# A change to a kernel

A Trainium2 kernel in raw Bass. Each change is traced through the code before it is run; then its result is given, and at the end why.

## The inputs

From the reference program:

~~~python
D_MODEL = 2048
BATCH = 1
SEQ = 256
DEPTH = 1
CHUNK = 64
Q_BLOCK = 128
ROPE_THETA = 500000.0
EPS = 1e-6
NEG_INF = -1e30
N_BRANCHES = 2
MLA_HEADS = 8
MLA_NOPE = 128
MLA_ROPE = 64
MLA_V = 128
MLA_Q_RANK = 512
MLA_KV_RANK = 256
DSA_HEADS = 8
DSA_KV_HEADS = 2
DSA_GROUP = DSA_HEADS // DSA_KV_HEADS
DSA_HEAD_DIM = 128
DSA_ROT = DSA_HEAD_DIM // 4
IDX_HEADS = 16
IDX_DIM = 64
IDX_ROT = IDX_DIM // 4
DSA_TOPK_MAX = 256
PEER_HEADS = 8
PEER_N_KEYS = 128
PEER_N_EXPERTS = PEER_N_KEYS * PEER_N_KEYS
PEER_KEY_DIM = 128
PEER_TOPK = 16
PEER_TOKEN_BLOCK = 128
IN_SIZES = (
    MLA_Q_RANK,
    MLA_KV_RANK,
    MLA_ROPE,
    DSA_HEADS * DSA_HEAD_DIM,
    DSA_KV_HEADS * DSA_HEAD_DIM,
    DSA_KV_HEADS * DSA_HEAD_DIM,
    IDX_HEADS * IDX_DIM,
    IDX_DIM,
    IDX_HEADS,
    N_BRANCHES * D_MODEL,
)
IN_WIDTH = sum(IN_SIZES)
D_MIX = D_MODEL
MLSTM_WIDTH = D_MIX // 2
MLSTM_HEADS = 4
MLSTM_HEAD_DIM = MLSTM_WIDTH // MLSTM_HEADS
MLSTM_CHUNK = 128
CONV_WIDTH = 4
def setup_inputs(seed=0):
    out = dict(first_inputs(seed))
    for name, value in second_inputs(seed + 1).items():
        if name != "x":
            out[name + "_2"] = value
    return out
def setup_inputs(seed=0):
    import zlib
    import numpy as np
    out = dict(_drawn_inputs(seed))
    spreads = {}
    factors = {}
    for name, (base, spread) in spreads.items():
        noise = np.random.default_rng([zlib.crc32(name.encode()), seed]).standard_normal(out[name].shape)
        drawn = base * np.exp(spread * noise) if base else spread * noise
        out[name] = __import__('jax').numpy.asarray(drawn.astype(out[name].dtype))
    for name, factor in factors.items():
        out[name] = (out[name] * factor).astype(out[name].dtype)
    return out
~~~

## The kernel

This version passes the check below. Parts that the changes do not touch are left out, as marked.

~~~python
import math
from contextlib import ExitStack
import numpy as np
import concourse.bass as bass
from concourse import mybir
F32 = mybir.dt.float32
F32R = mybir.dt.float32r
I32 = mybir.dt.int32
U32 = mybir.dt.uint32
ALU = mybir.AluOpType
ACT = mybir.ActivationFunctionType
AX = mybir.AxisListType
P = 128
# ... lines 14 to 21 left out
HOT_DVE, HOT_PE, HOT_ACT, GROUPS = 57, 58, 60, 64
# ... lines 23 to 44 left out
def rope_and_masks():
    def rot(block, half):
        m = np.zeros((P, P), np.float32)
        for b in range(0, P, block):
            for i in range(half):
                m[b + half + i, b + i] = -1.0
                m[b + i, b + half + i] = 1.0
# ... lines 52 to 61 left out
    for kind, (block, rotated) in enumerate([(64, 64), (128, 32), (64, 16)]):
        half = rotated // 2
        inv = (np.float32(ROPE_THETA) ** (-(np.arange(half, dtype=np.float32) * 2.0) / np.float32(rotated))).astype(np.float32)
        for p in range(P):
            if p % block < rotated:
                freq[p, kind] = inv[(p % block) % half]
# ... lines 68 to 72 left out
def build_two_blocks(nc, a):
    base, evac = tile_bases()
    nstage = dict(STAGES)
    with ExitStack() as ctx:
        def sb(name, shape, dt=F32):
            return ctx.enter_context(nc.sbuf_tensor("sb_" + name, shape, dt))
        def sem(name):
            return ctx.enter_context(nc.semaphore(name))
        act_hl = sb("act_hl", [P, KT, 2 * T], F32R)
        w_hi = sb("w_hi", [P, 4, 512], F32R)
        w_lo = sb("w_lo", [P, 4, 512], F32R)
        raw = sb("raw", [P, 4, 1024])
        work = sb("work", [P, 128, T])
        consts = sb("consts", [P, 3, P])
        cols = sb("cols", [P, a["cols"].shape[1]])
        slots = sb("slots", [P, 3, T])
        scratch = sb("scratch", [P, 8, T])
        psum = ctx.enter_context(nc.psum_tensor("psum", [P, 8, 512], F32))
        ident, iota, ones = consts[:, 0, :], consts[:, 1, :], consts[:, 2, :]
        x_mid = nc.dram_tensor("x_mid", [P, KT, T], F32, kind="Internal").ap()
        acts_mid = nc.dram_tensor("acts_mid", [P, P, T], F32, kind="Internal").ap()
        def rows(lo, hi):
            return work[:, lo:hi, :]
        def flat(lo, hi):
            return work[:, lo:hi, :].rearrange("p r c -> p (r c)")
        c_mix, c_qn, c_kvn, c_ffn, c_fin, c_freq = (
            cols[:, lo:hi] for lo, hi in ((0, 16), (16, 20), (20, 22), (22, 38), (38, 54), (54, 57)))
        (c_n1, c_mlstm, c_n2, c_fin2, c_bias, c_half_pi, c_pair, c_eight, c_d) = (
            cols[:, lo:hi] for lo, hi in ((57, 73), (73, 81), (81, 97), (97, 113), (113, 114), (114, 115), (115, 117), (117, 125), (125, 133)))
        c_conv = cols[:, 133:197].rearrange("p (k j) -> p k j", j=4)
# ... lines 103 to 109 stand in the diff
        w_uk = flat(84, 92).rearrange("p (k n) -> p k n", k=2)
        w_uv = flat(92, 100).rearrange("p (k n) -> p k n", k=2)
        q_nope, q_rope, k_nope = rows(100, 108), rows(108, 112), rows(112, 120)
        v_row = flat(120, 128).rearrange("p (t n) -> p t n", t=QT)
        low_sq = rows(100, 106)
        pos_i, pos_f, turns = rows(100, 101), rows(101, 102), rows(102, 105)
        rope_s, rope_c = slots[:, :, :], scratch[:, 3:6, :]
        mats = flat(9, 15)[:, 0:11 * P].rearrange("p (m c) -> p m c", c=P)
        k_pe, ik = rows(25, 27), rows(17, 19)
        mask = rows(19, 21)
        dv_row = rows(21, 23)
        select = rows(23, 25)
        rot_tmp = rows(15, 17)
        s_sb = flat(95, 100)[:, 0:9 * P].rearrange("p (b n) -> p b n", b=3)
        p_t = flat(92, 95).rearrange("p (b n) -> p b n", b=2)
        iw_row = flat(31, 32)[:, 0:32].rearrange("p (t h) -> p t h", t=QT)
        small, soft_c = flat(31, 32)[:, 64:80], flat(31, 32)[:, 80:96].rearrange("p (b n t) -> p b n t", b=2, t=QT)
        relu = flat(92, 100)
        o_heads = rows(60, 76)
        gates, merged, x1 = [rows(76, 92), rows(0, 16)], rows(0, 16), rows(32, 48)
        h_ffn = rows(48, 64)
        peer_keys1 = rows(16, 24)
        peer_q = rows(64, 80)
        route_out = flat(80, 83).rearrange("p (t j s) -> p t j s", t=QT, j=3)
        ch_i = flat(83, 84)[:, 0:128].bitcast(U32).rearrange("p (h k) -> p h k", k=PEER_K)
        ch_b = flat(83, 84)[:, 128:256].bitcast(U32).rearrange("p (h k) -> p h k", k=PEER_K)
        key_scores = [flat(lo, lo + 8).rearrange("p (g n) -> p g n", n=NKEYS) for lo in (84, 116)]
        key_work = flat(92, 100).rearrange("p (g n) -> p g n", n=NKEYS)
        cand, cand_work = rows(100, 108), rows(108, 116)
        eq = flat(64, 72).rearrange("p (h k a) -> p h k a", h=PEER_HEADS, k=PEER_K)
# ... lines 140 to 147 left out
        gate_e = work[:, :, :]
# ... lines 149 to 176 left out
        x_rot, s_rot = rows(16, 18), rows(28, 32)
        y_cos, y_sin = rows(20, 24), rows(24, 28)
        glu_raw = flat(94, 95).rearrange("p (j n) -> p j n", n=32)
        glu_w = [flat(82, 86).rearrange("p (j n) -> p j n", n=P), flat(86, 90).rearrange("p (j n) -> p j n", n=P)]
        y_g = z_u
        peer_keys2 = flat(16, 17).rearrange("p (q n) -> p q n", q=2)
        x_loaded = [sem(f"x_loaded{c}") for c in range(4)]
        consts_loaded, small_loaded = sem("consts_loaded"), sem("small_loaded")
        keys_clear, keys_loaded = sem("keys_clear"), sem("keys_loaded")
        gates_ready, gated, merged_ready = sem("gates_ready"), sem("gated"), sem("merged_ready")
        pos_loaded = sem("pos_loaded")
        raw_loaded = [sem(f"raw_loaded{j}") for j in range(4)]
        hi_ready, lo_ready = sem("hi_ready"), sem("lo_ready")
        quarter_used = sem("quarter_used")
        tile_out = sem("tile_out")
        sq_ready, sum_ready, mean_ready, root_ready = sem("sq_ready"), sem("sum_ready"), sem("mean_ready"), sem("root_ready")
        act_ready = sem("act_ready")
        dve_step = sem("dve_step")
        norm_ready = sem("norm_ready")
        up_done, up_out = sem("up_done"), sem("up_out")
        angle_ready, sin_ready = sem("angle_ready"), sem("sin_ready")
        rot_done, rot_used = sem("rot_done"), sem("rot_used")
        turn_done, turn_out = sem("turn_done"), sem("turn_out")
        dots_done, relu_done, dots_used = sem("dots_done"), sem("relu_done"), sem("dots_used")
        s_done, s_shifted, p_exp, p_ready = sem("s_done"), sem("s_shifted"), sem("p_exp"), sem("p_ready")
        pt_done, pt_ready, o_done, o_ready = sem("pt_done"), sem("pt_ready"), sem("o_done"), sem("o_ready")
        x_again = sem("x_again")
        x_kept = sem("x_kept")
        out_stored = sem("out_stored")
        scores_done, scores_out, route_done = sem("scores_done"), sem("scores_out"), sem("route_done")
# ... lines 207 to 212 stand in the diff
        acts_loaded = [sem(f"acts_loaded{j}") for j in range(2)]
        c_hi, c_lo = sem("c_hi"), sem("c_lo")
        block_in, conv_done = sem("block_in"), sem("conv_done")
        masks_loaded, s5_loaded, glu_loaded = sem("masks_loaded"), sem("s5_loaded"), sem("glu_loaded")
        qk_ready, o_gate_ready = sem("qk_ready"), sem("o_gate_ready")
        vt_done, vt_out = sem("vt_done"), sem("vt_out")
        gate_bias, gt_done = sem("gate_bias"), sem("gt_done")
        ml_in, ml_out = sem("ml_in"), sem("ml_out")
        lf_ready, cum_done = sem("lf_ready"), sem("cum_done")
        diag_ready, row_done = sem("diag_ready"), sem("row_done")
        decay_in, decay_ready = sem("decay_in"), sem("decay_ready")
        kt_done, kw_ready = sem("kt_done"), sem("kw_ready")
        st_done, st_out = sem("st_done"), sem("st_out")
        qk_done, pm_ready = sem("qk_done"), sem("pm_ready")
        pmt_done, pmt_ready = sem("pmt_done"), sem("pmt_ready")
        num_done, num_out, inter_done, inter_out = sem("num_done"), sem("num_out"), sem("inter_done"), sem("inter_out")
        hm_ready, hmt_done, hmt_out = sem("hm_ready"), sem("hmt_done"), sem("hmt_out")
        s5_in, s5_out = sem("s5_in"), sem("s5_out")
        blk_ready, bt_done, bt_out = sem("blk_ready"), sem("bt_done"), sem("bt_out")
        table_in, table_ready = sem("table_in"), sem("table_ready")
        xs_done, xs_used, s_ready = sem("xs_done"), sem("xs_used"), sem("s_ready")
        ys_in, ys_done, ys_out, y_gelu = sem("ys_in"), sem("ys_done"), sem("ys_out"), sem("y_gelu")
        glu_ready, glu_done, glu_sig, glu_out = sem("glu_ready"), sem("glu_done"), sem("glu_sig"), sem("glu_out")
        rots = [(proj[:, IQ + 2 * j:IQ + 2 * j + 2], 2) for j in range(4)] + [(2, 2), (3, 2)]
        rots += [(q_rope[:, 0:2], 0), (q_rope[:, 2:4], 0), (0, 0), (1, 0)]
        rots += [(proj[:, DQ + 2 * j:DQ + 2 * j + 2], 1) for j in range(4)] + [(proj[:, DK:DK + 2], 1)]
        N_IDX_ROT, N_MLA_ROT, N_ROT = 6, 10, 15
        ATTENTION_STEPS = 31
        def rots_of(step):
            return [2 * step, 2 * step + 1] if step < 3 else [step + 3] if step < 12 else []
# ... lines 243 to 245 left out
        def tiles(eng, first, last, body):
            turns = (last - first) // 2
            if turns > 0:
                with eng.Fori(0, turns) as turn:
                    body(turn * 2 + first, 0)
                    body(turn * 2 + (first + 1), 1)
            if (last - first) % 2:
                body(first + 2 * turns, 0)
        def bank_of(b, first, u):
            return (b + first + u) % 2
        def stops_of(between, hot, n):
            inner = set(between) | {n}
            if hot:
                inner |= {hot[0], hot[0] + 2, hot[0] + GROUPS}
            return sorted(inner)
        def group_of(hot, first, i):
            if hot and hot[0] <= first < hot[0] + GROUPS:
                return i - hot[0], first - hot[0] >= 2
            return None, False
        def experts(pe, blk, sum_squares, gemm, quarter):
            sum_squares({1: 3, 2: 6}[blk], rows(0, 16), 16)
            gemm(f"wq{blk}", acts={1: 4, 2: 7}[blk])
            pe.wait_ge(tile_out, evac[f"u{blk}"])
            pe.wait_ge(keys_loaded, {1: 32, 2: 48}[blk])
            u = 16 * (blk - 1)
            for t in range(QT):
                for h in range(PEER_HEADS):
                    if u >= 2:
                        pe.wait_ge(scores_out, u - 1)
                    if blk == 1:
                        mm = pe.matmul(psum[:, 2 + u % 2, 0:T], peer_q[:, h, t * P:t * P + P], peer_keys1[:, h, :],
                                       start=True, stop=True)
                    else:
                        for q in range(2):
                            mm = pe.matmul(psum[:, 2 + u % 2, q * P:q * P + P], peer_q[:, 2 * h + q, t * P:t * P + P],
                                           peer_keys2[:, q, :], start=True, stop=True)
                    mm.then_inc(scores_done, 1)
                    u += 1
            def turn_slots():
                pe.wait_ge(route_done, blk)
                for t in range(QT):
                    for j in range(3):
                        mm = pe.transpose(psum[:, 4 + t, j * P:j * P + P], route_out[:, t, j, :], ident)
                    mm.then_inc(slots_done, 1)
            h0 = GROUPS * (blk - 1)
# ... lines 291 to 304 stand in the diff
                for c in range(4):
                    pe.wait_ge(lo_ready, (i + b) * 4 + c + 1)
                    for t in range(QT):
                        ps = psum[:, 2 * c + t, :]
                        c_h, c_l = (act_hl[:, par, lo + t * P:lo + t * P + P] for lo in (0, T))
                        pe.matmul(ps, c_h, w_hi[:, c, :], start=first, stop=False, skip_group_check=True)
                        pe.matmul(ps, c_h, w_lo[:, c, :], start=False, stop=False, skip_group_check=True)
                        mm = pe.matmul(ps, c_l, w_hi[:, c, :], start=False, stop=False, skip_group_check=True)
                    mm.then_inc(quarter_used, 1)
            out_tile(0, 0, True)
            tiles(pe, 1, 128, lambda i, u: out_tile(i, (1 + u) % 2, False))
            for c in range(4):
                pe.wait_ge(ffn_out, 8 * (blk - 1) + 2 * c + 2)
                for kk in range(4):
                    for t in range(QT):
                        mm = pe.transpose(psum[:, 2 * c + kk // 2, (kk % 2) * T + t * P:(kk % 2) * T + t * P + P],
                                          ffn[:, t, c * 512 + kk * P:c * 512 + kk * P + P], ident)
                mm.then_inc(ffn_turned, 1)
        def act_experts(act, blk, root, begin, stage, plain, split):
            begin(f"wq{blk}")
            root({1: 3, 2: 6}[blk])
            if blk == 1:
                act.wait_ge(keys_clear, 1)
                act.dma_start(peer_keys1[0:64, :, 0:P], a["keys1"][0:64]).then_inc(keys_loaded, 16)
                act.dma_start(peer_keys1[64:P, :, P:T], a["keys1"][64:P]).then_inc(keys_loaded, 16)
            else:
                act.wait_ge(act_ready, 28)
                act.dma_start(peer_keys2, a["keys2"]).then_inc(keys_loaded, 16)
            stage(f"wq{blk}", plain(f"wq{blk}", peer_q), begun=True)
            u = 16 * (blk - 1)
            for t in range(QT):
                for h in range(PEER_HEADS):
                    act.wait_ge(scores_done, u + 1)
                    act.copy(key_scores[t][:, 2 * h:2 * h + 2, :], psum[:, 2 + u % 2, 0:T].rearrange("p (q n) -> p q n", q=2)).then_inc(scores_out, 1)
                    u += 1
            act.wait_ge(x_kept, {1: 16, 2: 48}[blk])
            def exponentials():
                act.wait_ge(gate_exp_in, QT * blk)
                act.activation(ch_e, ch_e, ACT.Exp).then_inc(gate_exp, 1)
            def keep_slots():
                for t in range(QT):
                    act.wait_ge(slots_done, QT * (blk - 1) + t + 1)
                    act.copy(slots[:, :, t * P:t * P + P], psum[:, 4 + t, 0:3 * P].rearrange("p (j s) -> p j s", j=3)).then_inc(slots_ready, 1)
            def gelu(i, par):
                act.wait_ge(quarter_used, (i + base[f"u{blk}"]) * 4 + 4)
                turn = i - (par if blk == 1 else 1 - par)
                if blk == 2 or not isinstance(i, int) or i >= 2:
                    act.wait_ge(acts_stored[par], turn * 8 + 1024 * (blk - 1))
                act.activation(acts_out[:, par, :], psum[:, par, 0:T], ACT.Gelu).then_inc(tile_out, 1)
# ... lines 354 to 360 stand in the diff
            act.wait_ge(tile_out, evac[f"u{blk}"] + 128)
            def high(i, u):
                par = (b + u) % 2
                act.wait_ge(quarter_used, i * 4 + (4 * b - 4))
                act.wait_ge(weighed, i + (128 * (blk - 1) + 1))
                act.copy(act_hl[:, u, 0:T], gate_e[:, i, :]).then_inc(c_hi, 1)
                split(i + b, par, True)
            if blk == 1:
                tiles(act, 0, 100, high)
                act_s5_loads(act)
                tiles(act, 100, 106, high)
                act_s5_decay(act)
                tiles(act, 106, 108, high)
                act_s5_turn(act)
                tiles(act, 108, 128, high)
            else:
                tiles(act, 0, 128, high)
            act.wait_ge(quarter_used, 4 * (b + 128))
            for c in range(4):
                for t in range(QT):
                    act.copy(ffn[:, t, c * 512:c * 512 + 512], psum[:, 2 * c + t, :]).then_inc(ffn_out, 1)
        def dve_experts(dve, blk, link, rms, split_act, low, stage):
            dve.wait_ge(tile_out, evac[f"wq{blk}"])
            rms({1: 3, 2: 6}[blk], x1, 16, D, {1: c_ffn, 2: c_n2}[blk], h_ffn, rows(0, 16), begun=f"wq{blk}")
            split_act(h_ffn, 4 * base[f"wq{blk}"], norm=True)
            stage(f"wq{blk}")
            def top16(v, i, s, w, groups):
                some = PEER_HEADS
                for lo in range(0, groups, some):
                    for g in range(lo, lo + some):
# ... lines 391 to 412 left out
            topf4 = top_f.rearrange("p (h q) k -> p h q k", q=2)
            cube = [P, PEER_HEADS, PEER_K, PEER_K]
            def choose():
                for t in range(QT):
                    if t == 0:
                        dve.wait_ge(scores_out, 16 * blk)
                    yield from top16(top_v, top_i, key_scores[t], key_work, 16)
                    link(dve.tensor_copy(top_f, top_i))
                    link(dve.tensor_tensor(cand.rearrange("p h (x y) -> p h x y", x=PEER_K), top4[:, :, 0, :].unsqueeze(3).broadcast_to(cube),
                                           top4[:, :, 1, :].unsqueeze(2).broadcast_to(cube), ALU.add))
                    yield
                    yield from top16(ch_v, ch_i, cand, cand_work, PEER_HEADS)
                    dve.tensor_tensor(ch_e[:, t], ch_v, ch_v[:, :, 0:1].broadcast_to([P, PEER_HEADS, PEER_K]), ALU.subtract).then_inc(gate_exp_in, 1)
                    dve.tensor_scalar(ch_b, ch_i, 15, None, ALU.bitwise_and)
                    link(dve.tensor_scalar(ch_i, ch_i, 4, None, ALU.logical_shift_right))
                    for q, place in enumerate((ch_i, ch_b)):
                        link(dve.tensor_copy(ch_f, place))
                        link(dve.tensor_tensor(eq, iota[:, 0:PEER_K].unsqueeze(1).unsqueeze(1).broadcast_to(cube),
                                               ch_f.unsqueeze(3).broadcast_to(cube), ALU.is_equal))
                        yield
                        link(dve.tensor_tensor(eq, eq, topf4[:, :, q, :].unsqueeze(2).broadcast_to(cube), ALU.mult))
                        yield
                        link(dve.tensor_reduce(route_out[:, t, 1 + q, :].rearrange("p (h k) -> p h k", k=PEER_K), eq, AX.X, ALU.add))
                        yield
            def finish_choice():
                dve.wait_ge(gate_exp, blk)
                link(dve.tensor_reduce(ch_s[:, :, 0:8], ch_e, AX.X, ALU.add))
                link(dve.reciprocal(ch_s[:, :, 8:16], ch_s[:, :, 0:8]))
                dve.tensor_tensor(route_out[:, :, 0, :].rearrange("p t (h k) -> p t h k", k=PEER_K), ch_e,
                                  ch_s[:, :, 8:16].unsqueeze(3).broadcast_to([P, QT, PEER_HEADS, PEER_K]), ALU.mult).then_inc(route_done, 1)
            h0 = GROUPS * (blk - 1)
# ... lines 444 to 458 stand in the diff
                dve.wait_ge(c_hi, i + (128 * (blk - 1) + 1))
                dve.tensor_tensor(act_hl[:, u, T:2 * T], gate_e[:, i, :], act_hl[:, u, 0:T].bitcast(F32), ALU.subtract).then_inc(c_lo, 1)
                low(i + b, (b + u) % 2)
            first = 0
            if blk == 1:
                tiles(dve, 0, 106, lows)
                first = 106
                for _ in dve_s5_inputs(dve, link):
                    lows(first, first % 2)
                    first += 1
            tiles(dve, first, 128, lambda i, u: lows(i, (first + u) % 2))
            dve.wait_ge(x_again, 32 * blk)
            def add_experts(some):
                c = some.start // 4
                dve.wait_ge(ffn_turned, 4 * (blk - 1) + c + 1)
                x2 = x_t[:, some].rearrange("p (b k) t -> p b (k t)", b=2)
                link(dve.tensor_tensor(x2, psum[:, 2 * c:2 * c + 2, :], x2, ALU.add))
            return add_experts
        def tv(n, k=1):
            return tiny[:, 8 * n:8 * (n + k)]
        g_row = tv(0, 2).rearrange("p (c g) -> p c g", c=QT)
        g_li, g_f = g_row[:, :, 0:4], g_row[:, :, 4:8]
        as_ch = lambda v: v.rearrange("p (c h) -> p c h", c=QT)
        soft, lf, cum, total, b_v = tv(2), tv(3), tv(4), tv(5), tv(6)
        d_max, m_int, m_t, neg_m = tv(7), tv(8), tv(9), tv(10)
        e_in = tv(11, 3)
        e_out = tv(14, 3)
        b_max, m_loc, m_new, w_k = tv(17)[:, 0:4], tv(17)[:, 4:8], tv(18)[:, 0:4], tv(18)[:, 4:8]
        den, r_den, ssq, ms, rt = tv(19), tv(20), tv(21), tv(22), tv(23)
        s_int = tv(24)
# ... lines 489 to 559 left out
        def act_mlstm(act):
            for m in range(8):
                act.wait_ge(vt_done, m + 1)
                act.copy(v_one[:, :, m // 2, (m % 2) * P:(m % 2) * P + P],
# ... lines 564 to 576 left out
            for g in range(8):
                act.wait_ge(st_done, g + 1)
                act.copy(state[:, g, :], psum[:, 2 + g % 2, 0:257]).then_inc(st_out, 1)
            for u in range(8):
# ... lines 581 to 583 left out
                act.copy(pt_m[:, u % 2, :], psum[:, 6 + u % 2, 0:P]).then_inc(pmt_ready, 1)
                act.wait_ge(num_done, u + 1)
                act.copy(nums[:, u, :], psum[:, 2 + u % 2, 0:257]).then_inc(num_out, 1)
            act.wait_ge(ml_in, 4)
            act.activation(rt, ms, ACT.Sqrt).then_inc(ml_out, 1)
        def dve_mlstm(dve, link):
            dve.wait_ge(tile_out, evac["out2"])
            dve.memset(v_one[:, :, :, 256:257], 1.0)
            dve.tensor_scalar(z_g[:, 0, :], z_g[:, 0, :], c_bias, None, ALU.add).then_inc(gate_bias, 1)
# ... lines 593 to 596 left out
            dve.tensor_scalar(soft, soft, 1.0, None, ALU.add).then_inc(ml_in, 1)
            dve.wait_ge(ml_out, 2)
            dve.scalar_tensor_tensor(as_ch(lf), g_f, 0.0, as_ch(soft), ALU.min, ALU.subtract).then_inc(lf_ready, 1)
            dve.wait_ge(cum_done, 1)
            link(dve.tensor_copy(cum_both, psum[:, 5, 0:16]))
            link(dve.tensor_tensor(as_ch(b_v), g_li, as_ch(cum), ALU.subtract))
# ... lines 603 to 606 left out
            for u in range(8):
                ins = dve.scalar_tensor_tensor(decay[:, u, :], psum[:, 6 + u // 4, (u % 4) * P:(u % 4) * P + P], cum[:, u:u + 1], causal,
                                               ALU.add, ALU.add)
            link(dve.tensor_reduce(b_max, psum[:, 6, :].rearrange("p (h n) -> p h n", n=P), AX.X, ALU.max))
            dve.tensor_reduce(d_max, decay, AX.X, ALU.max)
            link(dve.tensor_tensor(m_loc, total[:, 0:4], b_max, ALU.add))
            link(dve.tensor_tensor(m_new, total[:, 0:4], m_loc, ALU.max))
            dve.tensor_copy(m_int[:, 0:4], cum[:, 0:4])
            link(dve.tensor_tensor(m_int[:, 4:8], cum[:, 4:8], m_new, ALU.add))
            link(dve.tensor_tensor(m_t, m_int, d_max, ALU.max))
            dve.tensor_scalar(neg_m, m_t, -1.0, None, ALU.mult).then_inc(decay_in, 1)
            dve.tensor_tensor(e_in[:, 0:8], m_int, m_t, ALU.subtract)
            dve.tensor_scalar(e_in[:, 8:16], m_t, -1.0, None, ALU.mult)
            dve.tensor_tensor(e_in[:, 16:20], b_v[:, 0:4], b_max, ALU.subtract)
            dve.tensor_tensor(e_in[:, 20:24], m_loc, m_new, ALU.subtract).then_inc(ml_in, 1)
# ... lines 622 to 631 left out
            def add_inter(h):
                dve.wait_ge(inter_done, h + 1)
                dve.wait_ge(num_out, 5 + h)
                return dve.scalar_tensor_tensor(nums[:, 4 + h, :], psum[:, h % 2, 0:257], s_int[:, 4 + h:5 + h], nums[:, 4 + h, :],
                                                ALU.mult, ALU.add).then_inc(inter_out, 1)
# ... lines 637 to 651 left out
            link(dve.tensor_tensor(n256, n256, r_den.unsqueeze(2).broadcast_to([P, 8, 256]), ALU.mult))
            sq = nums_sq.rearrange("p (u n) -> p u n", u=8)
            link(dve.tensor_tensor(sq, n256, n256, ALU.mult))
            link(dve.tensor_reduce(ssq, sq, AX.X, ALU.add))
            dve.tensor_scalar(ms, ssq, 1.0 / MLSTM_DIM, EPS, ALU.mult, ALU.add).then_inc(ml_in, 1)
            dve.wait_ge(ml_out, 4)
            link(dve.reciprocal(r_den, rt))
            dve.tensor_tensor(n256, n256, r_den.unsqueeze(2).broadcast_to([P, 8, 256]), ALU.mult).then_inc(hm_ready, 1)
# ... lines 660 to 663 left out
        def pe_s5_inputs(pe):
            for part in range(2):
                pe.wait_ge(blk_ready, part + 1)
                for half in range(2):
                    for j in range(4):
                        k = 4 * half + j
                        mm = pe.transpose(psum[:, 3 + 2 * part + half, j * P:j * P + P], b_blk[part][:, k * P:k * P + P], ident)
# ... lines 671 to 722 left out
        def act_s5_inputs(act):
            for n in range(4):
                act.wait_ge(bt_done, n + 1)
                part, half = divmod(n, 2)
                act.copy(b_in[part][:, 4 * half:4 * half + 4, :].rearrange("p j s -> p (j s)"), psum[:, 3 + n, :]).then_inc(bt_out, 1)
# ... lines 728 to 750 left out
        def dve_s5_inputs(dve, link):
# ... lines 752 to 762 left out
            dve.tensor_scalar(cos, cos, -1.0, math.pi / 2, ALU.mult, ALU.add).then_inc(s5_in, 1)
# ... lines 764 to 767 left out
            dve.tensor_scalar(ar1, ar1, 1.0, None, ALU.subtract)
# ... lines 769 to 771 left out
            link(dve.tensor_tensor(d2, d2, t0, ALU.add))
            link(dve.reciprocal(d2, d2))
            for out, x, y, op in ((fr, ar1, ai, ALU.add), (fi, ai, ar1, ALU.subtract)):
# ... lines 775 to 781 left out
            wide = lambda v: v.unsqueeze(2).broadcast_to(g16)
            for out, x, y, op in ((b_bar[0], b_raw[0], b_raw[1], ALU.subtract), (b_bar[1], b_raw[1], b_raw[0], ALU.add)):
                dve.tensor_tensor(out, x, wide(fr), ALU.mult)
                link(dve.tensor_tensor(b_tmp, y, wide(fi), ALU.mult))
# ... lines 786 to 788 left out
            pair = c_pair.unsqueeze(1).unsqueeze(3).broadcast_to(blk4)
            def to_blocks(dst, src):
                dve.tensor_tensor(dst.rearrange("p (g q h) -> p g q h", q=2, h=16), src.unsqueeze(2).broadcast_to(blk4), pair,
# ... lines 792 to 805 left out
        def dve_s5(dve, link):
            mag, th = s5v[:, 4, :], s5v[:, 5, :]
            def y_leave(j):
                dve.wait_ge(ys_done, 4 * j + 4)
                dve.scalar_tensor_tensor(y_g[:, j, :], z_u[:, j, :], c_d[:, j:j + 1], psum[:, 4 + j % 2, 0:T], ALU.mult, ALU.add).then_inc(ys_out, 1)
            magic = 12582912.0
            def turns(j):
                if j:
                    dve.wait_ge(table_ready, j)
                for k in range(4):
                    speed = th[:, 4 * j + k:4 * j + k + 1]
                    dve.tensor_scalar(turn_t[:, k, 0:P], iota, speed, None, ALU.mult)
                    ins = dve.tensor_scalar(turn_t[:, k, P:T], iota, float(P), speed, ALU.add, ALU.mult)
                link(ins)
            def near(_):
                link(dve.tensor_scalar(near_t, turn_t, magic, None, ALU.add))
                link(dve.scalar_tensor_tensor(near_t, near_t, magic, turn_t, ALU.subtract, ALU.subtract))
                dve.scalar_tensor_tensor(turn_t, near_t, -1.0, near_t, ALU.mult, ALU.max).then_inc(table_in, 1)
            def follow(g):
# ... lines 825 to 828 left out
                cs, sn = (t[j % 2][:, i, :].unsqueeze(1).broadcast_to(two) for t in (cos_t, sin_t))
                m = mag[:, g:g + 1].broadcast_to([P, T])
# ... lines 831 to 835 left out
                dve.tensor_tensor(x_rot[:, 0, :], x_cos[:, 0, :], x_sin[:, 1, :], ALU.add)
                link(dve.tensor_tensor(x_rot[:, 1, :], x_cos[:, 1, :], x_sin[:, 0, :], ALU.subtract))
# ... lines 838 to 840 left out
                dve.tensor_tensor_scan(s_rot[:, b, :], m, x_rot[:, 0, :], 0.0, ALU.mult, ALU.add)
                dve.tensor_tensor_scan(s_rot[:, b + 1, :], m, x_rot[:, 1, :], 0.0, ALU.mult, ALU.add).then_inc(s_ready, 1)
                dve.wait_ge(s_ready, g + 1)
            def convolve(k):
# ... lines 845 to 847 left out
                for tap in (3, 2, 1, 0):
# ... lines 849 to 851 left out
                    else:
                        ins = dve.scalar_tensor_tensor(qk[:, k, lag:T], z_qk[:, k, 0:T - lag], w, qk[:, k, lag:T], ALU.mult, ALU.add)
# ... lines 854 to 875 left out
        def dve_glu(dve):
            eight = c_eight.unsqueeze(1).unsqueeze(3).broadcast_to([P, 8, 8, 16])
            dve.wait_ge(glu_loaded, 16)
            dve.wait_ge(ys_done, S5_TILES)
            for part in range(2):
                src = glu_raw[:, :, 16 * part:16 * part + 16].unsqueeze(2).broadcast_to([P, 8, 8, 16])
# ... lines 882 to 887 left out
        def _(sp):
# ... lines 889 to 897 left out
            def stream(stage, w, between={}, beside=None, apart=0):
# ... lines 899 to 917 left out
                for stop in sorted(between) + [nstage[stage]]:
                    tiles(sp, first, stop, lambda i, u: both(i, u, first))
# ... lines 920 to 974 left out
        def _(pe):
# ... lines 976 to 983 left out
            def gemm(stage, halves=1, steps_between=(), between={}, acts=0, hot=None):
# ... lines 985 to 1013 left out
                for stop in stops_of(between, hot, nstage[stage]):
                    tiles(pe, first, stop, lambda i, u: tile_and_group(i, u, first))
# ... lines 1016 to 1060 left out
            def rotate(j):
# ... lines 1062 to 1067 left out
                if isinstance(x, int):
# ... lines 1069 to 1073 left out
            def dots(batch):
                t, h0 = batch // 2, 8 * (batch % 2)
# ... lines 1076 to 1078 left out
                for n in range(8):
                    h = h0 + n
# ... lines 1081 to 1146 left out
        def _(act):
# ... lines 1148 to 1156 left out
            def split(T0, par, wait):
                for c in range(4):
# ... lines 1159 to 1163 left out
                    act.copy(w_hi[:, c, :], raw[:, 2 * par + c // 2, (c % 2) * 512:(c % 2) * 512 + 512]).then_inc(hi_ready, 1)
            def begin(name):
                split(base[name], base[name] % 2, base[name] > 0)
            def stage(name, leave=None, steps_between=(), between={}, begun=False, hot=None):
# ... lines 1168 to 1182 left out
                for stop in stops_of(between, hot, n):
                    tiles(act, first, stop, lambda i, u: body(i, u, first))
# ... lines 1185 to 1189 left out
            def plain(name, dst):
                b = base[name]
                def leave(i, par):
                    act.wait_ge(quarter_used, (i + b) * 4 + 4)
                    act.copy(dst[:, i, :], psum[:, par, 0:T]).then_inc(tile_out, 1)
# ... lines 1195 to 1206 left out
            for m in range(24):
                act.wait_ge(up_done, m + 1)
                bank = 3 + m % 2
                if m < 8:
                    act.copy(q_nope[:, m, :], psum[:, bank, 0:T]).then_inc(up_out, 1)
                elif m < 12:
                    act.copy(q_rope[:, m - 8, :], psum[:, bank, 0:T]).then_inc(up_out, 1)
                elif m < 20:
                    act.copy(k_nope[:, m - 12, :], psum[:, bank, 0:T]).then_inc(up_out, 1)
                else:
                    t, n = divmod(m - 20, 2)
                    act.copy(v_row[:, t, n * 512:n * 512 + 512], psum[:, bank, :]).then_inc(up_out, 1)
            for t in range(QT):
                act.wait_ge(turn_done, t + 1)
                act.copy(dv_row[:, t, :], psum[:, 7, 0:T])
# ... lines 1222 to 1236 left out
            def probs_leave(p):
# ... lines 1238 to 1241 left out
                act.copy(p_t[:, p % 2, :], psum[:, 4 + p % 2, 0:3 * P]).then_inc(pt_ready, 1)
            def values_leave(p):
                act.wait_ge(o_done, p + 1)
                act.copy(o_heads[:, p, :], psum[:, 6 + p % 2, 0:T]).then_inc(o_ready, 1)
# ... lines 1246 to 1248 left out
                        values_leave(p)
                    for p in in_step(step, 13, 16):
                        probs_leave(p)
                    for batch in in_step(step, 5, 4):
                        relus(batch)
                    for p in in_step(step, 10, 16):
                        exponentials1(p)
                    yield
            def gate_leave(i, par):
                act.wait_ge(quarter_used, (i + base["gates1"]) * 4 + 4)
                act.copy(gates[i // 16][:, i % 16, :], psum[:, par, 0:T]).then_inc(tile_out, 1)
            stage("gates1", gate_leave, steps_between=attend())
            act.wait_ge(tile_out, evac["branch1"])
            for g in gates:
                act.activation(g, g, ACT.Sigmoid).then_inc(gates_ready, 1)
            stage("branch1")
            stage("out1")
            act_experts(act, 1, root, begin, stage, plain, split)
            root(4)
            act.dma_start(flat(127, 128), a["tri"]).then_inc(masks_loaded, 16)
            act.dma_start(glu_raw, a["glu"]).then_inc(glu_loaded, 16)
            act_s5_inputs(act)
            begin("z2")
            root(5)
            stage("z2", plain("z2", z), steps_between=act_s5(act), begun=True)
            act_glu(act)
            act_mlstm(act)
            stage("out2")
            act_experts(act, 2, root, begin, stage, plain, split)
            root(7)
# ... lines 1279 to 1284 stand in the diff
                    e = gate_e[:, i, :]
                    pool.tensor_tensor(e, acts_in[:, slot, :], e, ALU.mult).then_inc(weighed, 1)
                tiles(pool, 0, 128, weigh)
                if blk == 0:
                    for g in range(S5_TILES):
                        j, i = divmod(g, 4)
                        cs, sn = (t[j % 2][:, i, :].unsqueeze(1).broadcast_to([P, 2, T]) for t in (cos_t, sin_t))
                        pool.wait_ge(s_ready, g + 1)
                        if g >= 2:
                            pool.wait_ge(ys_done, g - 1)
                        b = 2 * (g % 2)
                        pool.tensor_tensor(y_cos[:, b:b + 2, :], s_rot[:, b:b + 2, :], cs, ALU.mult)
                        pool.tensor_tensor(y_sin[:, b:b + 2, :], s_rot[:, b:b + 2, :], sn, ALU.mult).then_inc(ys_in, 1)
        @block.vector
        def _(dve):
            steps = [0]
            def link(ins):
                steps[0] += 1
                ins.then_inc(dve_step, 1)
                dve.wait_ge(dve_step, steps[0])
            def rms(n, src, nt, dim, gain, dst, scr, begun=None, before=None):
                for lo in range(0, nt, 4):
                    some = slice(lo, min(lo + 4, nt))
                    if n == 0:
                        dve.wait_ge(x_loaded[lo // 4], 16)
                    if before:
                        before(some)
                    dve.tensor_tensor(scr[:, some], src[:, some], src[:, some], ALU.mult).then_inc(sq_ready, 1)
                dve.wait_ge(sq_ready, SQ_BASE[n] + -(-nt // 4))
                link(dve.tensor_tensor(dst, src, gain.unsqueeze(2).broadcast_to([P, nt, T]), ALU.mult))
                if begun:
                    low(base[begun], base[begun] % 2)
                dve.wait_ge(sum_ready, n + 1)
                dve.tensor_scalar(stat[:, 0, :], psum[:, SQ_BANK[n], 0:T], 1.0 / dim, EPS, ALU.mult, ALU.add).then_inc(mean_ready, 1)
                dve.wait_ge(root_ready, n + 1)
                link(dve.reciprocal(stat[:, 2, :], stat[:, 1, :]))
            def scaled(dst):
                return dve.tensor_tensor(dst, dst, stat[:, 2, :].unsqueeze(1).broadcast_to([P, dst.shape[1], T]), ALU.mult)
            def split_act(src, used, norm=False, begun=None):
                if used:
                    dve.wait_ge(quarter_used, used)
                for c in range(4):
                    some = slice(4 * c, 4 * c + 4)
# ... lines 1328 to 1330 left out
                    dve.tensor_tensor(act_hl[:, some, T:2 * T], src[:, some], act_hl[:, some, 0:T].bitcast(F32), ALU.subtract).then_inc(act_ready, 1)
                    if begun and c == 0:
                        low(base[begun], base[begun] % 2)
            def low(T0, par):
                for c in range(4):
                    dve.wait_ge(hi_ready, T0 * 4 + (c + 1))
                    dve.tensor_tensor(w_lo[:, c, :], raw[:, 2 * par + c // 2, (c % 2) * 512:(c % 2) * 512 + 512],
                                      w_hi[:, c, :].bitcast(F32), ALU.subtract).then_inc(lo_ready, 1)
            def stage(name, leave=None, steps_between=(), between={}, begun=True, hot=None):
# ... lines 1340 to 1354 left out
                for stop in stops_of(between, hot, n):
# ... lines 1356 to 1359 left out
                    else:
                        tiles(dve, first, stop, lambda i, u: body(i, u, first))
# ... lines 1362 to 1374 left out
            dve.tensor_scalar(rope_c, rope_c, -1.0, math.pi / 2, ALU.mult, ALU.add).then_inc(angle_ready, 2)
# ... lines 1376 to 1385 left out
            def rotated(j):
                x, kind = rots[j]
                bank = 2 + j if j < 6 else 6 + j % 2
                cos = rope_c[:, kind, :].unsqueeze(1).broadcast_to([P, 2, T])
                sin = rope_s[:, kind, :].unsqueeze(1).broadcast_to([P, 2, T])
# ... lines 1391 to 1393 left out
                if isinstance(x, int):
# ... lines 1395 to 1397 left out
                    dve.tensor_tensor(dst, dst, rot_tmp[:, 0, :], ALU.add).then_inc(rot_used, 1)
                else:
                    dve.tensor_tensor(rot_tmp, psum[:, bank, :].rearrange("p (a t) -> p a t", a=2), sin, ALU.mult)
                    link(dve.tensor_tensor(x, x, cos, ALU.mult))
                    dve.tensor_tensor(x, x, rot_tmp, ALU.add).then_inc(rot_used, 1)
            def index(batch):
                t, h0 = batch // 2, 8 * (batch % 2)
# ... lines 1405 to 1408 left out
                for n in range(8):
                    h = h0 + n
                    ins = dve.scalar_tensor_tensor(select[:, t, 0:nk], relu[:, n * nk:n * nk + nk], iw_row[:, t, h:h + 1],
                                                   (select if h else mask)[:, t, 0:nk], ALU.mult, ALU.add)
# ... lines 1413 to 1429 left out
            def shift(p):
# ... lines 1431 to 1435 left out
                for t in range(QT):
                    at, nk = P * t, P * (t + 1)
                    ins = dve.scalar_tensor_tensor(s_sb[:, p % 3, at:at + nk], psum[:, 2 + p % 2, at:at + nk], scale,
                                                   (select if br else mask)[:, t, 0:nk], ALU.mult, ALU.add)
# ... lines 1440 to 1470 left out
            def merge(i, par):
# ... lines 1472 to 1479 left out
                dve.tensor_tensor(merged[:, i, :], gates[0][:, i, :], gates[1][:, i, :], ALU.add).then_inc(merged_ready, 1)
# ... lines 1481 to 1485 left out
            def residual(i, par):
                dve.wait_ge(quarter_used, (i + base["out1"]) * 4 + 4)
                dve.tensor_tensor(x1[:, i, :], psum[:, par, 0:T], x1[:, i, :], ALU.add).then_inc(tile_out, 1)
# ... lines 1489 to 1503 left out
            def residual2(i, par):
                dve.wait_ge(quarter_used, (i + base["out2"]) * 4 + 4)
                dve.tensor_tensor(x1[:, i, :], psum[:, par, 0:T], x1[:, i, :], ALU.add).then_inc(tile_out, 1)
# ... lines 1507 to 1513 left out
def reduce_angle(dve, link, angle, turns):
    magic = 12582912.0
    link(dve.tensor_scalar(turns, angle, 1 / (2 * math.pi), magic, ALU.mult, ALU.add))
    link(dve.tensor_scalar(turns, turns, magic, None, ALU.subtract))
    for part in TWO_PI:
        link(dve.scalar_tensor_tensor(angle, turns, -part, angle, ALU.mult, ALU.add))
# ... lines 1520 to 1525 left out
def lay_out(i):
    x = {k: np.asarray(v) for k, v in i.items()}
    col = lambda v: v.reshape(-1, P).T
# ... lines 1529 to 1543 left out
    d = {
        "x": by_rows(x["x"][0].T, KT),
        "positions": x["positions"].reshape(T),
        "cols": np.ascontiguousarray(np.concatenate([col(x["norm_mix_g"]), col(x["mla_q_norm_g"]), col(x["mla_kv_norm_g"]),
                                col(x["norm_ffn_g"]), col(x["norm_final_g"]), freq,
                                col(x["norm1_g_2"]), col(x["mlstm_norm_g_2"]), col(x["norm2_g_2"]), col(x["final_g_2"]),
                                bias, np.full((P, 1), math.pi / 2, np.float32), pair, eight, col(x["s5_d_2"]),
# ... lines 1551 to 1589 left out
~~~

## The check

Each version is built for the chip and then run in the instruction-level simulator with its race detector on. The run must end, and the outputs must be finite and agree with the reference within bounds. A version can fail by a data race, a semaphore race, a deadlock, NaN or inf, wrong values, a read of memory that it has not written, or a refusal by the build. The simulator fills memory that was never written with NaN and refuses most reads of bytes that still belong to an earlier tile.

## Change 1, to the kernel above

~~~diff
--- before.py
+++ after.py
@@ -103,7 +103,13 @@
         stat = scratch[:, 0:3, :]
         acts_out = sb("acts_out", [P, 2, T])
         acts_in = sb("acts_in", [P, 2, T])
-        onehot = scratch.rearrange("p (s h) (b n) -> p s (h b) n", s=2, n=P)
+        slot_hot = sb("slot_hot", [P, 8, P], F32R)
+        gate_hot = sb("gate_hot", [P, 8, 2, P], F32R)
+        equal2 = scratch[:, 4:8, :].rearrange("p (h b) n -> p h (b n)", h=2).rearrange("p h (j n) -> p h j n", n=P)
+        gate_parts = scratch[:, 2:4, :]
+        gate_low = scratch[:, 0:2, :].rearrange("p a b -> p (a b)").rearrange("p (n t) -> p n t", t=4)
+        def hot_bank(half):
+            return psum[:, 4 + 2 * half:6 + 2 * half, :].rearrange("p b (j q n) -> p (b j) q n", q=2, n=P)
         x_t, tmp = rows(0, 16), rows(16, 32)
         proj = rows(32, 60)
         w_uq = flat(60, 84).rearrange("p (k n) -> p k n", k=4)
@@ -207,6 +213,7 @@
         gate_exp_in, gate_exp = sem("gate_exp_in"), sem("gate_exp")
         slots_done, slots_ready = sem("slots_done"), sem("slots_ready")
         hot_ready, hot_used, gate_out = sem("hot_ready"), sem("hot_used"), sem("gate_out")
+        hot_equal, parts_out = sem("hot_equal"), sem("parts_out")
         weighed = sem("weighed")
         ffn_out, ffn_turned = sem("ffn_out"), sem("ffn_turned")
         acts_stored = [sem(f"acts_stored{j}") for j in range(2)]
@@ -291,14 +298,14 @@
             def hot(g, half, wait):
                 pe.wait_ge(hot_ready, g + (h0 + 1))
                 if wait or blk == 2:
-                    pe.wait_ge(gate_out, g + (h0 - 1))
+                    pe.wait_ge(parts_out, g + (h0 - 1))
                 for j in range(4):
-                    mm = pe.matmul(psum[:, 6 + half, j * P:j * P + P], onehot[:, 0, 4 * half + j, :], onehot[:, 1, 4 * half + j, :],
+                    mm = pe.matmul(hot_bank(half)[:, j, :, :], slot_hot[:, 4 * half + j, :], gate_hot[:, 4 * half + j, :, :],
                                    start=True, stop=True)
                 mm.then_inc(hot_used, 1)
             gemm(f"u{blk}", between={SLOTS_TILE: turn_slots}, hot=(HOT_PE, hot))
             pe.wait_ge(tile_out, evac[f"u{blk}"] + 128)
-            pe.wait_ge(gate_out, GROUPS * blk)
+            pe.wait_ge(parts_out, GROUPS * blk)
             b = base[f"v{blk}"]
             def out_tile(i, par, first):
                 pe.wait_ge(c_lo, i + (128 * (blk - 1) + 1))
@@ -354,7 +361,10 @@
             h0 = GROUPS * (blk - 1)
             def gather(g, half, _):
                 act.wait_ge(hot_used, g + (h0 + 1))
-                act.copy(gate_e[:, :, bass.ds(g * 4, 4)], psum[:, 6 + half, :].rearrange("p (t n) -> p n t", t=4)).then_inc(gate_out, 1)
+                act.copy(gate_e[:, :, bass.ds(g * 4, 4)], hot_bank(half)[:, :, 0, :].rearrange("p t n -> p n t"))
+                if not isinstance(g, int) or g or blk == 2:
+                    act.wait_ge(gate_out, g + h0)
+                act.copy(gate_low, hot_bank(half)[:, :, 1, :].rearrange("p t n -> p n t")).then_inc(parts_out, 1)
             stage(f"u{blk}", gelu, between={EXP_TILE: exponentials, SLOTS_TILE: keep_slots}, hot=(HOT_ACT, gather))
             b = base[f"v{blk}"]
             act.wait_ge(quarter_used, 4 * b)
@@ -444,15 +454,19 @@
             def hot(g, half, wait):
                 if isinstance(g, int) and g == 0:
                     dve.wait_ge(slots_ready, 2 * blk)
+                    link(dve.tensor_copy(gate_parts[:, 0, :].bitcast(F32R), slots[:, 0, :]))
+                    link(dve.tensor_tensor(gate_parts[:, 1, :], slots[:, 0, :], gate_parts[:, 0, :], ALU.subtract))
                 if wait or blk == 2:
                     dve.wait_ge(hot_used, g + (h0 - 1))
                 four = [P, 4, P]
-                dve.tensor_tensor(onehot[:, 0, 4 * half:4 * half + 4, :], iota.unsqueeze(1).broadcast_to(four),
-                                  slots[:, 1, bass.ds(g * 4, 4)].unsqueeze(2).broadcast_to(four), ALU.is_equal)
-                for j in range(4):
-                    col, w = (slots[:, n, bass.ds(g * 4 + j, 1)] for n in (2, 0))
-                    ins = dve.tensor_scalar(onehot[:, 1, 4 * half + j, :], iota, col, w, ALU.is_equal, ALU.mult)
-                ins.then_inc(hot_ready, 1)
+                mine = slice(4 * half, 4 * half + 4)
+                wide = lambda v: v[:, bass.ds(g * 4, 4)].unsqueeze(2).broadcast_to(four)
+                lane = iota.unsqueeze(1).broadcast_to(four)
+                dve.tensor_tensor(equal2[:, half], lane, wide(slots[:, 2]), ALU.is_equal).then_inc(hot_equal, 1)
+                dve.tensor_tensor(slot_hot[:, mine, :], lane, wide(slots[:, 1]), ALU.is_equal)
+                dve.wait_ge(hot_equal, g + (h0 + 1))
+                dve.tensor_tensor(gate_hot[:, mine, 0, :], equal2[:, half], wide(gate_parts[:, 0]), ALU.mult)
+                dve.tensor_tensor(gate_hot[:, mine, 1, :], equal2[:, half], wide(gate_parts[:, 1]), ALU.mult).then_inc(hot_ready, 1)
             stage(f"u{blk}", steps_between=choose(), between={SLOTS_TILE: finish_choice}, begun=False, hot=(HOT_DVE, hot))
             b = base[f"v{blk}"]
             def lows(i, u):
@@ -1279,6 +1293,11 @@
         @block.gpsimd
         def _(pool):
             for blk in range(2):
+                def add_low(g, half):
+                    pool.wait_ge(parts_out, g + (GROUPS * blk + 1))
+                    e = gate_e[:, :, bass.ds(g * 4, 4)]
+                    pool.tensor_tensor(e, gate_low, e, ALU.add).then_inc(gate_out, 1)
+                tiles(pool, 0, GROUPS, add_low)
                 pool.wait_ge(gate_out, GROUPS * (blk + 1))
                 def weigh(i, slot):
                     pool.wait_ge(acts_loaded[slot], (i - slot) * 8 + (16 + 1024 * blk))
~~~

### Trace

1. Hunks in order.
   - Buffers: `onehot` (all of scratch) goes. New are `slot_hot` [P,8,128] F32R, `gate_hot` [P,8,2,128] F32R, `equal2` (scratch rows 4-7), `gate_parts` (rows 2-3), `gate_low` (rows 0-1) and `hot_bank(half)` (PSUM banks 4,5 or 6,7).
   - Semaphores `hot_equal` and `parts_out` are new.
   - PE `hot`: F32R matmul into `hot_bank`, with waits on `parts_out` instead of `gate_out`.
   - ACT `gather`: two copies, a wait on `gate_out`, an increment of `parts_out`.
   - DVE `hot`: hi/low split at g=0, four tensor_tensor ops per group, `hot_equal`.
   - Pool: `add_low` loop of 64 groups, incrementing `gate_out`.

2. Space. Bytes per partition: act_hl 16*512*4=32768, w_hi and w_lo 16384, raw 16384, work 131072, consts 1536, cols at least 197*4=788, slots 3072, scratch 8192, acts_out and acts_in 4096. The printed sum is 214292. The additions are 4096+8192=12288, giving 226580 against 229376 active bytes, 2796 spare. The Trainium skill (SBUF) speaks of about 208 KiB, 212992, after descriptor scratch. The passing kernel already exceeds that, so the full 16 KiB carveout is not in force in this build. The printed buffers fit. Any further `sb` call would have to stand in left-out lines, so a small risk stays.

3. Shapes. `equal2` half 0 is rows 4,5 = 512 elements = 4x128, half 1 is rows 6,7. `gate_low` is 512 elements as [128,4]. `hot_bank` holds (j q n) = 2*2*128 = 512 per bank. The b stride 512 equals 2*256, so (b j) merges to 4 steps of 256. Each matmul output is 256 columns and stays in one bank: j=0,1 in the first, j=2,3 in the second. Does the second `start=True` in a bank harm the first? It clears bits and not data, as the Trainium skill on PSUM states, and neither product accumulates further.

4. Legality and values. `slot_hot` and `gate_hot` are written by DVE directly as F32R, as `act_hl` and `w_lo` are. `gate_parts[:, 0]` is rounded through a bitcast F32R output, and the difference is exact in F32. Multiplication by 0 or 1 keeps the hi part, and the low part is rounded once more. Product [a,n] = sum over s of slot_hot[s,a]*gate[s,n], with slots row 1 for a, row 2 for n and row 0 for weight. These are the same roles as in the removed code. Pool adds SBUF operands only, so the ban on GpSimd touching PSUM is kept.

5. DVE, g=0 in blk 1. `slots_ready` >= 2, then copy with `link`, then subtract with `link`, so both parts have landed before the multiplies. Does g=0 arrive as an int on DVE? That is decided in the left-out lines of `stage`; the old `slots_ready` wait hung on the same test. Thus the int case is likely the one that occurs. `equal2` increments `hot_equal` to 1, the multiplies wait for g+h0+1 = 1, and the last one increments `hot_ready`.

6. DVE reuse. g=2 waits `hot_used` >= 1, i.e. PE finished g=0. PE started g=0 only after `hot_ready` 1, set by the last reader of `equal2` half 0, so `equal2`, `slot_hot` and `gate_hot` half 0 are all free. g=63 waits 62, completion of g=61. Block 2, g=0 waits 64-1=63, covering g=62 of block 1. g=1 waits 64. `hot_equal` there runs 65 to 128 against waits g+65.

7. PE banks. Are banks 4,5 free at g=0, given that `turn_slots` wrote them and ACT read them? `slots_ready` rises after each copy, DVE waits for both before `hot_ready`, and PE waits for that. For g=2 PE waits `parts_out` >= 1, set by the second ACT copy of g=0. ScalarE is strict FIFO, so the first copy of those banks is finished as well. g=63 waits 62; block 2 starts at 63. The gemm uses banks 0,1 and scores use 2,3. `out_tile` takes all eight banks after `parts_out` >= 64*blk and the last `tile_out`. Neither bank pair is shared with a live writer.

8. ACT to Pool. g=0: copy hi to gate_e columns 0-3, copy low, `parts_out`=1. Pool waits g+1=1, adds, `gate_out`=1. g=1: hi copy to columns 4-7, disjoint from Pool's columns; then `gate_out` >= 1 frees `gate_low`. g=30 waits 30, g=63 waits 63. If g is a register expression worth 0 in block 1, the wait is for 0 and passes. Block 2: g=0 waits 64, Pool waits 65. Every wait needs only an earlier group's add, and that add needs only `parts_out` already raised: no cycle.

9. Pool against itself. `weigh` reads gate_e written by `add_low`. The Trainium skill (GPSIMD) warns that Pool instructions are not ordered across cores without a semaphore. Here `pool.wait_ge(gate_out, GROUPS * (blk + 1))` follows and asks for 64 or 128 completions. Pool enters block 1's loop after its S5 products, which end before block 2 gates begin.

10. Scratch aliases. `stat` is rows 0-2. Can rms(3) still use row 1 or 2 when `gate_low` or `gate_parts` is written? Rows 1 and 2 are consumed before h_ffn is scaled and split. The wq gemm, the scores and the route choice follow from it, hence also `hot_ready` and `hot_used`. Going out, rms(4) writes row 0 on DVE after `lows`, which waits `c_hi`. ACT raises that after `weighed`, and Pool raises `weighed` after `gate_out` reached 64. So every read of `gate_low` precedes it. `rope_c` (rows 3-5) belongs to block 1 attention, before the experts.

11. Former `gate_out` waiters: PE's two waits are moved to `parts_out`, which suits them because they guard PSUM. Pool's wait keeps the finished sum. A waiter in left-out lines would see a later increment, which is a stricter condition.

12. Weighing. The riskiest new access is ACT's rewrite of the single `gate_low` buffer while Pool may still read it. `act.wait_ge(gate_out, g + h0)` closes it exactly. The next is Pool's read-modify-write of gate_e before `weigh`, closed by the retained `gate_out` wait. No ordering, shape or value fault follows from the printed lines; the narrow SBUF margin is the remaining doubt. The forecast is a pass.

Verdict before the run: it passes the check (chance of passing: 83 in 100).

### Result

The version passed the check. It also gave the right result on a Trainium2 chip.

## Why change 1 passed

A near version was refused by the build:

~~~text
ValueError: I-12539 (InstTensorTensor): ins[0], tensor 'psum', is in PSUM, which the Pool engine (nc.gpsimd) cannot read or write, and the compiler refuses it. Issue this instruction on nc.vector or nc.scalar, or give it a tensor in SBUF
  line 1289, in build_two_blocks: @block.gpsimd
  line 1296, in _: tiles(pool, 0, GROUPS, add_low)
  line 256, in tiles: body(turn * 2 + first, 0)
  line 1295, in add_low: pool.tensor_tensor(e, hot_bank(half)[:, :, 1, :].rearrange("p t n -> p n t"), e, ALU.add).then_inc(gate_out, 1)
~~~

From that version to this one (the hunks that bear on the fault; 3 others are left out):

~~~diff
--- before.py
+++ after.py
@@ -108,4 +108,5 @@
         equal2 = scratch[:, 4:8, :].rearrange("p (h b) n -> p h (b n)", h=2).rearrange("p h (j n) -> p h j n", n=P)
         gate_parts = scratch[:, 2:4, :]
+        gate_low = scratch[:, 0:2, :].rearrange("p a b -> p (a b)").rearrange("p (n t) -> p n t", t=4)
         def hot_bank(half):
             return psum[:, 4 + 2 * half:6 + 2 * half, :].rearrange("p b (j q n) -> p (b j) q n", q=2, n=P)
@@ -361,5 +362,8 @@
             def gather(g, half, _):
                 act.wait_ge(hot_used, g + (h0 + 1))
-                act.copy(gate_e[:, :, bass.ds(g * 4, 4)], hot_bank(half)[:, :, 0, :].rearrange("p t n -> p n t")).then_inc(high_out, 1)
+                act.copy(gate_e[:, :, bass.ds(g * 4, 4)], hot_bank(half)[:, :, 0, :].rearrange("p t n -> p n t"))
+                if not isinstance(g, int) or g or blk == 2:
+                    act.wait_ge(gate_out, g + h0)
+                act.copy(gate_low, hot_bank(half)[:, :, 1, :].rearrange("p t n -> p n t")).then_inc(parts_out, 1)
             stage(f"u{blk}", gelu, between={EXP_TILE: exponentials, SLOTS_TILE: keep_slots}, hot=(HOT_ACT, gather))
             b = base[f"v{blk}"]
@@ -1291,7 +1295,7 @@
             for blk in range(2):
                 def add_low(g, half):
-                    pool.wait_ge(high_out, g + (GROUPS * blk + 1))
+                    pool.wait_ge(parts_out, g + (GROUPS * blk + 1))
                     e = gate_e[:, :, bass.ds(g * 4, 4)]
-                    pool.tensor_tensor(e, hot_bank(half)[:, :, 1, :].rearrange("p t n -> p n t"), e, ALU.add).then_inc(gate_out, 1)
+                    pool.tensor_tensor(e, gate_low, e, ALU.add).then_inc(gate_out, 1)
                 tiles(pool, 0, GROUPS, add_low)
                 pool.wait_ge(gate_out, GROUPS * (blk + 1))
~~~

The easiest place to break was the low half of each gate product. The matmul leaves it in PSUM at `hot_bank(half)[:, :, 1, :]`, and the add is done on Pool. The near version gave that PSUM view straight to `pool.tensor_tensor`. The build refused it: "tensor 'psum', is in PSUM, which the Pool engine (nc.gpsimd) cannot read or write".

Here ScalarE, which may read PSUM, first runs `act.copy(gate_low, ...)`. Pool then adds `gate_low`, an SBUF view of scratch rows 0-1, to `e`. The deciding rule stands in both the message and the Trainium skill's PSUM page: GpSimd cannot touch PSUM.

The staging buffer is single, so it needs its own ordering, and the code supplies it. Group g's low copy waits `act.wait_ge(gate_out, g + h0)`, that is, for Pool's previous add. At g=1 in block 1 this is 1, and at g=0 in block 2 it is 64. Pool waits `parts_out` for g+1 or g+65. That increment sits on the second ScalarE copy, behind the high copy in a queue that the skill calls strict FIFO. The near version's message shows only the operand fault. What a missing `gate_out` wait would do is not run.

The trace in hindsight. The forecast was right. Step 4 decided it with "Pool adds SBUF operands only", the very rule the near version broke, and step 8 closed the reuse of `gate_low`. No step that the verdict rests on is false, but two are loosely worded. Step 9 says Pool enters "block 1's loop" after its S5 products. Those stand under `if blk == 0` after the first block's `weigh`, so it is the loop of Pool's `blk` = 1, called block 2 elsewhere in the trace. Step 10 says rows 1 and 2 are consumed before `h_ffn` is scaled, but `scaled` itself reads `stat[:, 2, :]`. Row 2 is free only after that scaling, which still precedes the gates. The space sum recounts to 214292+12288=226580, leaving 2796 of 229376 bytes. The reuse waits of g=63 in block 1 recount to 62 on DVE's `hot_used`, 62 on PE's `parts_out` and 63 on ACT's `gate_out`.

Step 2 left open whether an unseen `sb` call fills the margin; the accepted build settles that it fits. Step 5 rested on left-out `stage` lines for the integer g=0, and step 10 partly on unseen users of scratch. The pass in the simulator and the right result on the chip agree with both.

To carry over. When a change moves part of a PSUM evacuation to Pool, check that every Pool operand is in SBUF. If one staging buffer carries the data there, check that its writer waits for Pool's previous read.
